# A change to a kernel

A Trainium2 kernel in Tile for eight cores. Each change is traced through the code before it is run; then its result is given, and at the end why.

## The inputs

From the reference program:

~~~python
D_MODEL = 1024
BATCH = 1
SEQ = 512
DEPTH = 2
N_MIXERS = 2
N_CONV_LAYERS = (DEPTH + 1) // 2
N_SGU_LAYERS = DEPTH // 2
CONV_WIDTH = 3
SGU_WIDTH = 2 * D_MODEL
SGU_HEADS = 8
SGU_HEAD_DIM = SGU_WIDTH // SGU_HEADS
CHUNK = 128
N_EXPERTS = 16
N_GROUPS = 4
EXPERTS_PER_GROUP = N_EXPERTS // N_GROUPS
TOP_K = 2
EXPERT_FF = D_MODEL // 2
DEEPNORM_ALPHA = (2 * DEPTH) ** 0.25
DEEPNORM_BETA = (8 * DEPTH) ** -0.25
LN_EPS = 1e-5
kernel_name = 'hybrid_conv_sgu_grouped_moe_deepnorm'
_drawn_inputs = setup_float32
def setup_float32(seed: int = 0) -> dict:
    key = jax.random.key(0)
    ks = jax.random.split(key, 20)
    f32 = jnp.float32
    D, E, F = D_MODEL, N_EXPERTS, EXPERT_FF
    nrm = lambda k, shape, scale: jax.random.normal(k, shape, f32) * scale
    return {
        'x': nrm(ks[0], (BATCH, SEQ, D), 1.0),
        'a_w_in': nrm(ks[1], (N_CONV_LAYERS, D, 3 * D), D ** -0.5),
        'a_conv_w': nrm(ks[2], (N_CONV_LAYERS, CONV_WIDTH, D), CONV_WIDTH ** -0.5),
        'a_w_out': nrm(ks[3], (N_CONV_LAYERS, D, D), D ** -0.5 * DEEPNORM_BETA),
        'b_w_in': nrm(ks[4], (N_SGU_LAYERS, D, 2 * SGU_WIDTH), D ** -0.5),
        'b_ln_g': 1.0 + nrm(ks[5], (N_SGU_LAYERS, SGU_WIDTH), 0.02),
        'b_ln_b': nrm(ks[6], (N_SGU_LAYERS, SGU_WIDTH), 0.02),
        'b_ws': nrm(ks[7], (N_SGU_LAYERS, SGU_HEADS, CHUNK, CHUNK), CHUNK ** -0.5),
        'b_bs': 1.0 + nrm(ks[8], (N_SGU_LAYERS, SGU_HEADS, CHUNK), 0.1),
        'b_w_out': nrm(ks[9], (N_SGU_LAYERS, SGU_WIDTH, D), SGU_WIDTH ** -0.5 * DEEPNORM_BETA),
        'router_w': nrm(ks[10], (D, E), D ** -0.5),
        'router_bias': nrm(ks[11], (E,), 0.01),
        'moe_w_gate': nrm(ks[12], (DEPTH, E, D, F), D ** -0.5),
        'moe_w_up': nrm(ks[13], (DEPTH, E, D, F), D ** -0.5),
        'moe_w_down': nrm(ks[14], (DEPTH, E, F, D), F ** -0.5 * DEEPNORM_BETA),
        'ln_mix_g': 1.0 + nrm(ks[15], (DEPTH, D), 0.02),
        'ln_mix_b': nrm(ks[16], (DEPTH, D), 0.02),
        'ln_ffn_g': 1.0 + nrm(ks[17], (DEPTH, D), 0.02),
        'ln_ffn_b': nrm(ks[18], (DEPTH, D), 0.02),
    }
def setup_float32(seed=0):
    import zlib
    import numpy as np
    out = dict(_drawn_inputs(seed))
    spreads = {}
    factors = {'b_ln_g': 3.956, 'b_ln_b': 5.588}
    for name, (base, spread) in spreads.items():
        noise = np.random.default_rng([zlib.crc32(name.encode()), seed]).standard_normal(out[name].shape)
        drawn = base * np.exp(spread * noise) if base else spread * noise
        out[name] = __import__('jax').numpy.asarray(drawn.astype(out[name].dtype))
    for name, factor in factors.items():
        out[name] = (out[name] * factor).astype(out[name].dtype)
    return out
def setup_inputs():
    return {k: jnp.asarray(v).astype(jnp.bfloat16) for k, v in setup_float32(0).items()}
~~~

## The kernel

This version passes the check below. Parts that the changes do not touch are left out, as marked.

~~~python
import numpy as np
import ml_dtypes
import concourse.bass as bass
from contextlib import ExitStack, contextmanager
from concourse import mybir
from concourse.kernels.custom_comms.operand import get_peer_info
from concourse.libnrt import PhysicalAddress
from concourse.replica_groups import logical_to_physical_core_id
F32 = mybir.dt.float32
I32 = mybir.dt.int32
BF = mybir.dt.bfloat16
ALU = mybir.AluOpType
ACT = mybir.ActivationFunctionType
AX = mybir.AxisListType
GROUPS = [list(range(8))]
ALPHA = 4.0 ** 0.25
EPS = 1e-5
CAP = (96, 104)
ROUNDS = (512 + min(CAP) - 1) // min(CAP) - 1
PIECES = ((0, 256), (256, 384), (384, 512))
def input_shard_spec():
    a = ("core_a", "core_b", "hbm")
    return {
        "a_conv_w": (None, None, a),
        "b_ln_g": (None, a),
        "b_ln_b": (None, a),
        "b_ws": (None, a, None, None),
        "b_bs": (None, a, None),
        "moe_w_gate": (None, a, None, None),
        "moe_w_up": (None, a, None, None),
        "moe_w_down": (None, a, None, None),
    }
def chip_first(arm):
    rank = arm.logical % 8
    phys = logical_to_physical_core_id(arm.logical - rank, arm.node_id_4)
    return rank, PhysicalAddress.from_phys(phys, node_id=arm.node_id_4)
def const_table():
    t = np.zeros((128, 4 * 128), np.float32)
    p = np.arange(128)
    t[p, p] = 1.0
    t[:, 128:256] = (p[:, None] < p[None, :])
    t[:, 256:384] = ((p[:, None] % 64) == (p[None, :] % 64)) / 1024.0
    t[:, 384:512] = p[None, :] + 1.0
    return t.astype(ml_dtypes.bfloat16)
def sel_table():
    t = np.zeros((16, 8, 128), np.float32)
    for v in range(8):
        for h in range(2):
            t[2 * v + h, v, h * 64:(h + 1) * 64] = 1.0
    return t.reshape(16, 1024).astype(ml_dtypes.bfloat16)
def kernel(tc, ins, outs):
    nc = tc.nc
    V, S, PE, G = nc.vector, nc.scalar, nc.tensor, nc.gpsimd
# ... lines 54 to 56 left out
    def after(inst, on, why="order"):
        tc.add_manual_dep(inst.ins, on.ins.name,
                          mybir.DependencyInfo(mybir.DependencyClass.Sync, mybir.DependencyReason.DATA), reason=why)
        return inst
    def follows(inst, on):
        tc.add_manual_dep(inst.ins, on.ins.name,
                          mybir.DependencyInfo(mybir.DependencyClass.NoSync, mybir.DependencyReason.DATA), reason="issue order")
    with ExitStack() as st:
        cp = st.enter_context(tc.sbuf_pool(name="consts", bufs=1))
        wk = st.enter_context(tc.sbuf_pool(name="work", bufs=1))
        sm = st.enter_context(tc.sbuf_pool(name="small", bufs=2))
        pp = st.enter_context(tc.psum_pool(name="ps", bufs=1))
        pw_ = st.enter_context(tc.psum_pool(name="warm", bufs=1))
        def bank(dt=F32, tag="bank"):
            n = 512 if dt == F32 else 1024
            return pp.tile([128, n], dt, tag=tag, name="bank", bufs=4 if tag == "bank" else 3)
        scr = pw_.tile([128, 512], F32, name="scr")
        filler = cp.tile([128, 512], BF, name="filler")
        V.memset(filler[:], 0.0)
        def warm(n, on=None):
            for i in range(n):
                m = PE.matmul(scr[:], lhsT=filler[:, 0:128], rhs=filler[:], start=True, stop=True)
                if on is not None:
                    after(m, on)
        def pulse(on, n=448):
            after(PE.matmul(scr[:, 0:n], lhsT=filler[:, 0:128], rhs=filler[:, 0:n], start=True, stop=True), on)
            return on
        dum = cp.tile([1, 1], F32, name="dum")
        def preload(func, src):
            return S.activation(out=dum[:], in_=src, func=func)
        cst = cp.tile([128, 512], BF, name="cst")
        every = [cp.tile([128, 4, 512], BF, name=f"every{h}") for h in range(2)]
        ga = cp.tile([128, 4, 2], F32, name="ga")
        gA = cp.tile([128, 8, 64], BF, name="gA")
        x2T = [cp.tile([128, 2, 2, 512], BF, name=f"x2T{f}", tag=f"x2{f}") for f in range(2)]
        xr = [cp.tile([128, 2, 1024], BF, name=f"xr{j}", tag=f"rv{j}") for j in range(2)]
        w_in = cp.tile([128, 3, 8, 128], BF, name="w_in", tag="w_in")
        wv = ins["a_w_in"][0].rearrange("(k p) (g c) -> g p k c", p=128, g=3)
        def load_x(j, eng):
            eng.dma_start(out=xr[j // 2][:, j % 2], in_=ins["x"][0, j * 128:(j + 1) * 128, :])
        def load_win(g, k0, k1):
            nc.sync.dma_start(out=w_in[:, g, k0:k1], in_=wv[g][:, k0:k1, bass.ds(pid * 128, 128)])
# ... lines 99 to 105 left out
        rows = cp.tile([16, 512], BF, name="rows")
        rw = cp.tile([128, 8, 16], BF, name="rw")
        cw = cp.tile([128, 3], BF, name="cw")
        xo = cp.tile([128, 512], BF, name="xo")
        rb = cp.tile([64, 16], BF, name="rb")
        sel8 = cp.tile([16, 8, 128], BF, name="sel8")
# ... lines 112 to 115 left out
        wsr = cp.tile([128, 128], BF, name="wsr")
# ... lines 117 to 126 left out
        grow = cp.tile([128, 256], BF, name="grow")
        bb = cp.tile([2, 256], BF, name="bb")
        sb2 = cp.tile([2, 4, 128], BF, name="sb2")
# ... lines 130 to 132 left out
        w_out = [cp.tile([128, 4, 1024], BF, name=f"w_out{q}", tag=f"so{q + 2}") for q in range(2)]
# ... lines 134 to 139 left out
        def load(t, src, on=None):
            d = nc.sync.dma_start(out=t, in_=src)
            return after(d, on) if on is not None else d
        wg, wu, wd = {}, {}, {}
        def load_gu(l, e, on):
            wg[l, e] = cp.tile([128, 8, 512], BF, name=f"wg{l}{e}", tag=f"wg{e}")
            wu[l, e] = cp.tile([128, 8, 512], BF, name=f"wu{l}{e}", tag=f"wu{e}")
            load(wg[l, e][:], ins["moe_w_gate"][l, e].rearrange("(k p) f -> p k f", p=128), on)
            load(wu[l, e][:], ins["moe_w_up"][l, e].rearrange("(k p) f -> p k f", p=128), on)
        def load_d(l, e, on):
            wd[l, e] = cp.tile([128, 4, 1024], BF, name=f"wd{l}{e}", tag=f"wd{e}")
            src = ins["moe_w_down"][l, e].rearrange("(k p) f -> p k f", p=128)
            if e == 0:
                load(wd[l, e][:], src, on)
            else:
                for o in (0, 512, 256, 768):
                    load(wd[l, e][:, :, o:o + 256], src[:, :, o:o + 256], on)
        sg_in = cp.tile([128, 2, 8, 256], BF, name="sg_in")
# ... lines 158 to 160 left out
        def load_sgin(on):
            for g in (1, 0):
                load(sg_in[:, g], sv[g][:, :, bass.ds(pid * 256, 256)], on)
        def load_sgout(on, k0, k1):
            while k0 < k1:
                q, k = divmod(k0, 4)
                if k == 0:
                    sg_out[q] = cp.tile([128, 4, 1024], BF, name=f"sg_out{q}", tag=f"so{q}")
                n = min(k1 - k0, 4 - k)
                load(sg_out[q][:, k:k + n], sov[:, k0:k0 + n], on)
                k0 += n
        with nc.allow_non_contiguous_dma(reason="small vectors"):
            nc.sync.dma_start(out=grow[:], in_=ins["b_ln_g"][0:1, :].broadcast_to([128, 256]))
            nc.sync.dma_start(out=bb[0:1], in_=ins["b_ln_b"][0:1, :])
        idb = cst[:, 0:128]
        ub = cst[:, 128:256]
        ones = cp.tile([128, 128], BF, name="ones")
        V.memset(ones[:], 1.0)
        warm(5)
        mhalf = cp.tile([128, 4], F32, name="mhalf")
        V.memset(mhalf[:], -0.5)
        onef = cp.tile([128, 128], F32, name="onef")
        V.memset(onef[:], 1.0)
        w4 = cp.tile([64, 4], F32, name="w4")
        for i in range(4):
            V.memset(w4[:, i:i + 1], float(4 - i))
        tie = cp.tile([64, 4, 4, 4], F32, name="tie")
        V.memset(tie[:], 0.0)
        for i in range(1, 4):
            V.memset(tie[:, :, i, 0:i], -1.2e-38)
        thr = cp.tile([1, 2, ROUNDS], F32, name="thr")
        for l in range(2):
            for i in range(ROUNDS):
                V.memset(thr[:, l, i:i + 1], float((i + 1) * CAP[l]))
        box = {}
        @contextmanager
        def exchanges(**named):
            with tc.collective(replica_groups=GROUPS, shared_outs=[t[:] for t in named.values()], sems=len(named)) as cc:
                box["cc"] = cc
                box["sem"] = dict(zip(named, cc.sems))
                yield
        def send(name, whole, kind, parts):
            n = 0
            for dst, src, pat, sizes in parts:
                n += box["cc"].remote_dma_broadcast_einops(dst, src, remote_sem=box["sem"][name], sizes=sizes or None, **{kind: pat})
            box["cc"].wait_inc(box["sem"][name], n, acquire=[whole])
        lnv = {}
        def ln_head(accs, logits=None):
            r = wk.tile([128, 512], F32, name="ln_r")
            junk = wk.tile([128, 512], BF, name="ln_junk")
            n = len(accs) + 1
            pst = bank()
            s12 = sm.tile([128, 2, n], F32, name=f"ln_s{n}")
            G.memset(s12[:, 0, n - 1:n], 0.0)
            G.memset(s12[:, 1, n - 1:n], EPS * 512)
            if logits is not None:
                pl, w = logits
                yT = wk.tile([128, 4, 128], F32, name="yT")
            for i, (lo, hi, p) in enumerate(accs):
                sl = slice(lo, hi)
                V.tensor_scalar(out=r[:, sl], in0=p, scalar1=1.0, scalar2=0.0, op0=ALU.mult, op1=ALU.add,
                                accum_out=s12[:, 0, i:i + 1])
                if i < n - 2:
                    S.activation(out=junk[:, sl], in_=r[:, sl], func=ACT.Square, accum_out=s12[:, 1, i:i + 1])
                else:
                    V.scalar_tensor_tensor(out=junk[:, sl], in0=r[:, sl], scalar=1.0, in1=r[:, sl], op0=ALU.mult,
                                           op1=ALU.mult, accum_out=s12[:, 1, i:i + 1])
                if logits is not None:
                    c0, c1 = lo // 128, hi // 128
                    pt = bank()
                    for c in range(c0, c1):
                        PE.transpose(pt[:, (c - c0) * 128:(c - c0 + 1) * 128], r[:, c * 128:(c + 1) * 128], idf[:])
                    S.copy(yT[:, c0:c1].rearrange("p a b -> p (a b)"), pt[:, 0:hi - lo])
            pi = PE.matmul(pst[:, 0:2 * n], lhsT=pair[:], rhs=s12[:].rearrange("p a b -> p (a b)"), start=True, stop=True)
            if logits is not None:
                for c in range(4):
                    for h in range(2):
                        box["pl"] = m = PE.matmul(pl[0:64, 0:16], lhsT=yT[:, c, h * 64:(h + 1) * 64], rhs=w[:, h, c],
                                                  start=(c == 0 and h == 0), stop=(c == 3 and h == 1))
                        if c == h == 0:
                            tc.add_manual_dep(m.ins, pi.ins.name, mybir.DependencyInfo(
                                mybir.DependencyClass.NoSync, mybir.DependencyReason.DATA), reason="statistics first")
            return r, (pst, n)
        def ln_mid(r, pst, g, keep=0, root=False):
            pst, n = pst
            mm = sm.tile([128, 2], F32, name="ln_mm")
            mi = V.tensor_reduce(out=mm[:], in_=pst[:, 0:2 * n].rearrange("p (a b) -> p a b", a=2), axis=AX.X, op=ALU.add)
            mu = mm[:, 0:1]
            box["mi"] = mi
            if keep:
                warm(keep, mi)
            nv = sm.tile([128, 1], F32, name="ln_nv")
            V.scalar_tensor_tensor(out=nv[:], in0=mu, scalar=mu, in1=mm[:, 1:2], op0=ALU.mult,
                                   op1=ALU.subtract, reverse1=True)
            rs = sm.tile([128, 1], F32, name="ln_rs")
            if root:
                rec = V.reciprocal(out=rs[:], in_=nv[:])
                S.activation(out=rs[:], in_=rs[:], func=ACT.Sqrt)
            else:
                G.tensor_tensor(out=rs[:], in0=nv[:], in1=mhalf[:, 0:1], op=ALU.pow)
            t = wk.tile([128, 512], F32, name="ln_t")
            def centre(f):
                sl = slice(f * 256, (f + 1) * 256) if root else slice(0, 512)
                return V.scalar_tensor_tensor(out=t[:, sl], in0=r[:, sl], scalar=mu, in1=g[:, sl], op0=ALU.subtract, op1=ALU.mult)
            ti = centre(0)
            if root:
                follows(ti, rec)
                box["centre"] = centre
            return mu, rs, t
        def ln_split(t, rs, b):
            y = wk.tile([128, 512], F32, name="ln_y")
            V.scalar_tensor_tensor(out=y[:], in0=t[:], scalar=rs[:], in1=b, op0=ALU.mult, op1=ALU.add)
            hi = wk.tile([128, 512], BF, name="y_hi")
            lo = wk.tile([128, 512], BF, name="y_lo")
            S.mul(hi[:], y[:], ALPHA)
            V.scalar_tensor_tensor(out=lo[:], in0=y[:], scalar=ALPHA, in1=hi[:], op0=ALU.mult, op1=ALU.subtract)
            return ((idb, hi), (idb, lo))
        def resid_into(p, lo, hi, res):
            for i, (m, y) in enumerate(res):
                PE.matmul(p, lhsT=m, rhs=y[:, lo:hi], start=(i == 0), stop=False)
        def overflow(l, nr, pos, acc):
            C = CAP[l]
            with tc.If(nr > 0):
                posr = sm.tile([128, 4, 2], F32, name="posr")
                V.tensor_scalar(out=posr[:], in0=pos[:], scalar1=float(-C), scalar2=None, op0=ALU.add)
                with tc.For_i(0, nr, 1):
                    P = wk.tile([128, 4, 2, C], BF, name="P2", tag="P")
                    Pg = wk.tile([128, 4, 2, C], BF, name="Pg2", tag="vn")
                    for j in range(4):
                        for e in range(2):
                            V.tensor_scalar(out=P[:, j, e], in0=cst[:, 384:384 + C], scalar1=posr[:, j, e:e + 1], scalar2=None, op0=ALU.is_equal)
                            V.tensor_scalar(out=Pg[:, j, e], in0=cst[:, 384:384 + C], scalar1=posr[:, j, e:e + 1],
                                            scalar2=ga[:, j, e:e + 1], op0=ALU.is_equal, op1=ALU.mult)
                    V.tensor_scalar(out=posr[:], in0=posr[:], scalar1=float(-C), scalar2=None, op0=ALU.add)
                    xg = wk.tile([128, 8, 2 * C], BF, name="xg2", tag="xg")
                    for k2 in range(4):
# ... lines 297 to 307 left out
                    PT = wk.tile([C, 2, 4, 128], BF, name="PT2", tag="tT")
                    V.tensor_copy(PT[:].rearrange("p a b c -> p (a b c)"), pT[0:C, :])
                    ys = []
                    for e in range(2):
# ... lines 312 to 315 left out
                        sg = wk.tile([C, 512], F32, name="sg2", tag="sg", bufs=2)
                        S.activation(out=sg[:], in_=pa[0:C], func=ACT.Silu)
                        hh = wk.tile([C, 512], BF, name="hh", tag="WTr")
                        V.tensor_tensor(out=hh[:], in0=pb[0:C], in1=sg[:], op=ALU.mult)
# ... lines 320 to 322 left out
                        hT = wk.tile([128, 4, C], BF, name="hT2", tag="hT", bufs=2)
                        V.tensor_copy(hT[:].rearrange("p a b -> p (a b)"), ph[:, 0:4 * C])
                        ye = wk.tile([C, 1024], BF, name=f"ye2{e}", tag=("ln_r", "yT")[e])
# ... lines 326 to 333 left out
                    for f in range(2):
                        for j in range(4):
# ... lines 336 to 338 left out
                            a = acc[f][:, j].rearrange("p a b -> p (a b)")
                            V.tensor_tensor(out=a, in0=pc[:], in1=a, op=ALU.add)
        WT = cp.tile([128, 128], BF, name="WT")
        def spatial():
            pw = bank(BF)
            seq(PE.transpose(pw[:, 0:128], wsr[:], idb))
            V.tensor_tensor(out=WT[:], in0=pw[:, 0:128], in1=uf[:], op=ALU.mult)
            def rowsum():
                pS = bank()
                seq(PE.matmul(pS[0:1, 0:128], lhsT=ones[:, 0:1], rhs=WT[:], start=True, stop=True))
                S.copy(sb2[0:1], pS[0:1, 0:128].unsqueeze(1).broadcast_to([1, 4, 128]))
            return rowsum
        def moe(accs, l):
            C = CAP[l]
            pl = bank()
            r, pst = ln_head(accs, (pl, gW[l]))
            mu, rs, t = ln_mid(r, pst, lnv[0, l][:])
            warm(5, box["pl"])
            z = sm.tile([64, 16], F32, name="z")
            V.scalar_tensor_tensor(out=z[:], in0=wsb[:, l, 0], scalar=mu[0:64, 0:1], in1=pl[0:64, 0:16], op0=ALU.mult,
                                   op1=ALU.subtract, reverse1=True)
            V.scalar_tensor_tensor(out=z[:], in0=z[:], scalar=rs[0:64], in1=wsb[:, l, 1], op0=ALU.mult, op1=ALU.add)
            yb = wk.tile([128, 512], BF, name="yb")
            tr = wk.tile([128, 512], F32, name="ln_tr")
            S.mul(tr[:, 256:512], t[:, 256:512], rs[:])
            G.tensor_tensor(out=yb[:, 256:512], in0=tr[:, 256:512], in1=lnv[1, l][:, 256:512], op=ALU.add)
            V.scalar_tensor_tensor(out=yb[:, 0:256], in0=t[:, 0:256], scalar=rs[:], in1=lnv[1, l][:, 0:256],
                                   op0=ALU.mult, op1=ALU.add)
            def share(h):
                send(f"every{h}", every[h][:], "repeat", [(every[h][:], yb[h * 64:(h + 1) * 64], "R (q j) f -> S (R q) j f", dict(q=16, j=4))])
            share(0)
            sc = sm.tile([64, 16], F32, name="sc")
            sci = S.activation(out=sc[:], in_=z[:], func=ACT.Sigmoid)
            pulse(sci)
            preload(ACT.Silu, sc[0:1, 0:1])
            ln_vec(1, (2 * l, 2 * l + 1), sci)
            bi = sm.tile([64, 4, 4], F32, name="bi")
            bi2 = bi[:].rearrange("p a b -> p (a b)")
            pulse(V.tensor_tensor(out=bi2, in0=sc[:], in1=rbf[:], op=ALU.add))
            dif = sm.tile([64, 4, 4, 4], F32, name="dif")
            cmp = sm.tile([64, 4, 4, 4], F32, name="cmp")
            rank = sm.tile([64, 4, 4], F32, name="rank")
            wsel = sm.tile([64, 4, 4], F32, name="wsel")
            gsum = sm.tile([64, 4], F32, name="gsum")
            prs = sm.tile([64, 4, 6], F32, name="prs")
            gs = sm.tile([64, 4], F32, name="gs")
            gm = sm.tile([64, 1], F32, name="gm")
            cand = sm.tile([64, 4], F32, name="cand")
            cm = sm.tile([64, 1], F32, name="cm")
            scg = sm.tile([64, 4, 4], F32, name="scg")
            last = None
            for op in (
                lambda: V.tensor_scalar(out=scg[:].rearrange("p a b -> p (a b)"), in0=sc[:], scalar1=1.2e-38, scalar2=None, op0=ALU.max),
                lambda: V.tensor_tensor(out=dif[:], in0=bi[:].unsqueeze(2).broadcast_to([64, 4, 4, 4]),
                                        in1=bi[:].unsqueeze(3).broadcast_to([64, 4, 4, 4]), op=ALU.subtract),
                lambda: V.tensor_tensor(out=prs[:, :, 0:3], in0=bi[:, :, 0:3], in1=bi[:, :, 1:4], op=ALU.add),
                lambda: V.tensor_tensor(out=cmp[:], in0=dif[:], in1=tie[:], op=ALU.is_gt),
                lambda: V.tensor_tensor(out=prs[:, :, 3:5], in0=bi[:, :, 0:2], in1=bi[:, :, 2:4], op=ALU.add),
                lambda: V.tensor_tensor(out=prs[:, :, 5:6], in0=bi[:, :, 0:1], in1=bi[:, :, 3:4], op=ALU.add),
                lambda: V.tensor_reduce(out=rank[:], in_=cmp[:], axis=AX.X, op=ALU.add),
                lambda: V.tensor_reduce(out=gs[:], in_=prs[:], axis=AX.X, op=ALU.max),
                lambda: V.scalar_tensor_tensor(out=wsel[:], in0=rank[:], scalar=1.5, in1=scg[:], op0=ALU.is_lt, op1=ALU.mult),
                lambda: V.tensor_reduce(out=gm[:], in_=gs[:], axis=AX.X, op=ALU.max),
                lambda: V.tensor_reduce(out=gsum[:], in_=wsel[:], axis=AX.X, op=ALU.add),
                lambda: V.scalar_tensor_tensor(out=cand[:], in0=gs[:], scalar=gm[:], in1=w4[:], op0=ALU.is_ge, op1=ALU.mult),
                lambda: V.reciprocal(out=gsum[:], in_=gsum[:]),
                lambda: V.tensor_reduce(out=cm[:], in_=cand[:], axis=AX.X, op=ALU.max),
                lambda: V.tensor_tensor(out=wsel[:], in0=wsel[:], in1=gsum[:].unsqueeze(2).broadcast_to([64, 4, 4]), op=ALU.mult),
            ):
                inst = op()
                if last is not None:
                    follows(inst, last[-1])
                last = (last or []) + [inst]
            for n in (2, 5, 7, 9, 11):
                pulse(last[n])
            gat = sm.tile([64, 16], F32, name="gat")
            gati = V.scalar_tensor_tensor(out=gat[:].rearrange("p (a b) -> p a b", a=4),
                                          in0=cand[:].unsqueeze(2).broadcast_to([64, 4, 4]), scalar=cm[:], in1=wsel[:],
                                          op0=ALU.is_equal, op1=ALU.mult)
            warm(1, gati)
            send("ga", ga[:], "rearrange", [(ga[:], gat[:], "R (q j) (S e) -> S (R q) j e", dict(q=16, j=4, S=8, e=2))])
            share(1)
            mk = sm.tile([128, 4, 2], BF, name="mk")
            mki = V.tensor_scalar(out=mk[:], in0=ga[:], scalar1=0.0, scalar2=None, op0=ALU.is_gt)
            ppos = bank()
            pv = ppos[:, 0:8].rearrange("p (j e) -> p j e", e=2)
            PE.matmul(pv, lhsT=ub, rhs=mk[:], start=True, stop=False)
            for j in range(3):
                PE.matmul(pv[:, j + 1:4], lhsT=ones[:], rhs=mk[:, j:j + 1].broadcast_to([128, 3 - j, 2]),
                          start=False, stop=(j == 2))
            pos = wk.tile([128, 4, 2], F32, name="pos")
            posi = V.scalar_tensor_tensor(out=pos[:], in0=pv, scalar=1.0, in1=mk[:], op0=ALU.add, op1=ALU.mult)
            pulse(posi, 512)
            pcn = bank()
            for j in range(4):
                PE.matmul(pcn[0:1, 0:2], lhsT=ones[:, 0:1], rhs=mk[:, j], start=(j == 0), stop=(j == 3))
            P = wk.tile([128, 4, 2, C], BF, name="P")
# ... lines 436 to 438 left out
            cnt = sm.tile([1, 1], F32, name="cnt")
            V.tensor_reduce(out=cnt[:], in_=pcn[0:1, 0:2], axis=AX.X, op=ALU.max)
            nrt = sm.tile([1, ROUNDS], F32, name="nrt")
            nrf = sm.tile([1, 1], F32, name="nrf")
            V.tensor_scalar(out=nrt[:], in0=thr[:, l], scalar1=cnt[:], scalar2=0.0, op0=ALU.is_lt, op1=ALU.add, accum_out=nrf[:])
            nri = sm.tile([1, 1], I32, name="nri")
            V.tensor_copy(nri[:], nrf[:])
            acc = [wk.tile([128, 4, 2, 256], BF, name=f"acc{f}", tag=("vt", "uT")[f]) for f in range(2)]
            for f in range(2):
                G.memset(acc[f][:], 0.0)
            gab = sm.tile([128, 4, 2], BF, name="gab")
# ... lines 450 to 456 left out
            xg = wk.tile([128, 8, 2 * C], BF, name="xg")
            box.pop("pe", None)
            def chunk(p, k, j):
                h, c = divmod(k, 4)
                seq(PE.matmul(p, lhsT=every[h][:, j, c * 128:(c + 1) * 128], rhs=P[:, j].rearrange("p e c -> p (e c)"),
                              start=(j == 0), stop=(j == 3)))
            def up_half(e, hk, which=(0, 1)):
                for q in which:
                    w, p = (wg, wu)[q][l, e], pgu[e][q]
                    for f in range(4):
                        for k in range(hk * 4, hk * 4 + 4):
                            seq(PE.matmul(p[:, f * C:(f + 1) * C], lhsT=w[:, k, f * 128:(f + 1) * 128],
                                          rhs=xg[:, k, e * C:(e + 1) * C], start=(f == 0 and k == 0), stop=(f == 3 and k == 7)))
# ... lines 470 to 479 left out
            PT = wk.tile([C, 2, 4, 128], BF, name="PT")
# ... lines 481 to 484 left out
            gsl = sm.tile([C, 2], F32, name="gsl")
# ... lines 486 to 502 left out
            for e in range(2):
# ... lines 504 to 507 left out
                sg = wk.tile([128, 512], F32, name="sg", bufs=2)
                sgi = S.activation(out=sg[:, 0:4 * C], in_=pgt[:, 0:4 * C], func=ACT.Silu)
                hT = wk.tile([128, 4, C], BF, name="hT", bufs=2)
                box["hT"] = V.tensor_tensor(out=hT[:].rearrange("p a b -> p (a b)"), in0=pup[:, 0:4 * C], in1=sg[:, 0:4 * C], op=ALU.mult)
                hTs.append(hT)
                if e == 0:
                    y = wk.tile([128, 512], F32, name="ln_y")
                    hi = wk.tile([128, 512], BF, name="y_hi")
                    lo = wk.tile([128, 512], BF, name="y_lo")
                    after(S.mul(y[:], t[:], rs[:]), sgi)
                    G.tensor_tensor(out=y[:], in0=y[:], in1=lnv[1, l][:], op=ALU.add)
                    res = ((idb, hi), (idb, lo))
                else:
                    after(S.mul(hi[:], y[:], ALPHA), sgi)
            ys = []
            for e in range(2):
                ye = wk.tile([C, 1024], BF, name="ye", bufs=2)
                for f in range(2):
# ... lines 526 to 531 left out
                    if f == 0:
                        yei = V.tensor_scalar(out=ye[:, 0:512], in0=py[0:C], scalar1=gsl[:, e:e + 1], scalar2=None, op0=ALU.mult)
                        if e == 0:
                            after(V.scalar_tensor_tensor(out=lo[:], in0=y[:], scalar=ALPHA, in1=hi[:], op0=ALU.mult,
                                                         op1=ALU.subtract), yei)
                    else:
                        S.mul(ye[:, 512:1024], py[0:C], gsl[:, e:e + 1])
# ... lines 539 to 541 left out
            part = cp.tile([128, 4096], BF, name="part", tag="pt")
            parts = {}
            n = 0
            for f, (lo, hi) in enumerate(PIECES):
# ... lines 546 to 548 left out
                for j0 in range(0, 4, jn):
# ... lines 550 to 552 left out
                    for j in range(j0, j0 + jn):
                        for h in range(2):
                            q = (j - j0) * 2 * w + h * w
                            if fold:
                                seq(PE.matmul(pc[:, q:q + w], lhsT=idb, rhs=av[:, j - j0, h], start=True, stop=False))
                            for e in range(2):
                                o = (lo // 256) * 512 + h * 256 + lo % 256
# ... lines 560 to 563 left out
                    if n == 1:
                        S.copy(dst.rearrange("p a b c -> p (a b c)"), pc[:])
                        G.tensor_tensor(out=dst, in0=dst, in1=av, op=ALU.add)
                    elif fold:
                        evac = S.copy(dst.rearrange("p a b c -> p (a b c)"), pc[:])
                    else:
                        V.tensor_tensor(out=dst, in0=pc[:].rearrange("p (a b c) -> p a b c", a=jn, b=2), in1=av, op=ALU.add)
                    n += 1
                send(f"recv{f}", recv[f][:], "rearrange",
                     [(recv[f][h * 64:(h + 1) * 64], parts[f][:, :, h], "R (S q) j f -> S (q j) R f", dict(S=8, q=16))
                      for h in range(2)])
            if l == 1:
                warm(2, pci)
            else:
                box["pas"] = [bank(tag="cmb") for _ in range(2)]
                for c in range(2):
                    after(PE.matmul(box["pas"][c][:], lhsT=bb[:, c * 128:(c + 1) * 128], rhs=sb2[:].rearrange("p a b -> p (a b)"),
                                    start=True, stop=False), pci)
            follows(preload(ACT.Sqrt, filler[0:1, 0:1]), evac)
            accs = []
            for f, (lo, hi) in enumerate(PIECES):
                p = bank()[:, 0:hi - lo]
                resid_into(p, lo, hi, res)
                for R in range(8):
                    m = PE.matmul(p, lhsT=idb, rhs=recv[f][:, R], start=False, stop=(R == 7))
                    if l == 0 and f == 0 and R == 0:
                        load_sgout(m, 3, 9)
# ... lines 591 to 594 left out
            for _ in range(2):
                follows(PE.matmul(scr[:], lhsT=filler[:, 0:128], rhs=filler[:], start=True, stop=True), m)
            return accs
        def out_proj(src, w, order, res):
            accs = []
            n = len(order)
            for lo, hi in ((0, 384), (384, 512)):
                po = bank(tag="cmb")[:, 0:hi - lo]
                resid_into(po, lo, hi, res)
                for i, k in enumerate(order):
                    for h in range(2):
                        lhsT, rhs = src(k), w(k)
                        m = PE.matmul(po[h * 64:(h + 1) * 64], lhsT=lhsT, rhs=rhs[:, h * 512 + lo:h * 512 + hi],
                                      start=False, stop=(i == n - 1))
                        box["po"] = m
                        if lo == 0 and i == 0 and h == 0:
                            first = m
                accs.append((lo, hi, po))
            return accs, first
        xT = cp.tile([128, 8, 512], BF, name="xT", tag="pt")
        pbch = {}
        def seq(m):
            if "pe" in box:
                follows(m, box["pe"])
            box["pe"] = m
        def flip(j):
            px = bank(BF)
            for k in range(8):
                seq(PE.transpose(px[:, k * 128:(k + 1) * 128], xr[j // 2][:, j % 2, k * 128:(k + 1) * 128], idb))
            box["flip"] = (S.copy if j == 2 else V.tensor_copy)(xT[:, :, j * 128:(j + 1) * 128], px[:].rearrange("p (k t) -> p k t", k=8))
        def proj(g, t0=0, t1=512, k0=0, k1=8):
            if g not in pbch:
                pbch[g] = bank(tag="cmb")
            for k in range(k0, k1):
                seq(PE.matmul(pbch[g][:, t0:t1], lhsT=w_in[:, g, k], rhs=xT[:, k, t0:t1], start=(k == 0), stop=(k == 7)))
        def idle(n):
            for _ in range(n):
                seq(PE.matmul(scr[:], lhsT=filler[:, 0:128], rhs=filler[:], start=True, stop=True))
        for j in range(4):
            flip(j)
            if j == 0:
                idle(2)
        idf = cp.tile([128, 128], F32, name="idf")
        follows(V.tensor_copy(idf[:], idb), box["flip"])
        pair = cp.tile([128, 128], F32, name="pair")
        V.tensor_copy(pair[:], cst[:, 256:384])
        cwf = cp.tile([128, 3], F32, name="cwf")
        follows(V.tensor_copy(cwf[:], cw[:]), box["flip"])
        dg = cp.tile([128, 3, 128], BF, name="dg")
        for k in range(3):
            V.tensor_scalar(out=dg[:, k], in0=idf[:], scalar1=cwf[:, k:k + 1], scalar2=None, op0=ALU.mult)
        a_hi = float(ml_dtypes.bfloat16(ALPHA))
        ida = cp.tile([128, 2, 128], BF, name="ida")
        V.tensor_scalar(out=ida[:, 0], in0=idf[:], scalar1=a_hi, scalar2=None, op0=ALU.mult)
        V.tensor_scalar(out=ida[:, 1], in0=idf[:], scalar1=ALPHA - a_hi, scalar2=None, op0=ALU.mult)
        uf = cp.tile([128, 128], BF, name="uf")
        V.tensor_tensor(out=uf[:], in0=ub, in1=idb, op=ALU.add)
        proj(1)
        plr = bank(BF)
        for c in range(4):
            seq(PE.transpose(plr[:, c * 16:(c + 1) * 16], rows[:, c * 128:(c + 1) * 128], idb[0:16, 0:16]))
        lnc = cp.tile([128, 4, 16], F32, name="lnc")
        V.tensor_copy(lnc[:].rearrange("p a b -> p (a b)"), plr[:, 0:64])
        rwf = cp.tile([128, 2, 4, 16], F32, name="rwf")
        V.tensor_copy(rwf[:].rearrange("p a b c -> p (a b c)"), rw[:].rearrange("p a b -> p (a b)"))
        rbf = cp.tile([64, 16], F32, name="rbf")
        follows(V.tensor_copy(rbf[:], rb[:]), box["flip"])
        gW = []
        red = cp.tile([128, 2, 2, 16], F32, name="red")
        for l in range(2):
            for n in range(2):
                w = cp.tile([128, 2, 4, 16], F32, name=f"gW{l}{n}") if n == 0 else wk.tile([128, 2, 4, 16], F32, name="bWt")
                for h in range(2):
                    row = n * 4 + l * 2 + h
                    V.tensor_tensor(out=w[:, h], in0=rwf[:, h], in1=lnc[:, :, row:row + 1].broadcast_to([128, 4, 16]), op=ALU.mult)
                V.tensor_reduce(out=red[:, l, n], in_=w[:].rearrange("p h c e -> p e (h c)"), axis=AX.X, op=ALU.add)
                if n == 0:
                    gW.append(w)
        csb = wk.tile([128, 512], F32, name="csb", tag="sg", bufs=2)
        S.copy(csb[:], pbch[1][:])
        rowsum = spatial()
        proj(2)
        rowsum()
        proj(0, 0, 512, 0, 3)
        yc = wk.tile([128, 514], BF, name="yc")
        V.memset(yc[:, 0:2], 0.0)
        V.tensor_tensor(out=yc[:, 2:514], in0=pbch[2][:], in1=csb[:], op=ALU.mult)
# ... lines 682 to 685 left out
        zsb = wk.tile([128, 512], F32, name="zsb", tag="sg", bufs=2)
        S.copy(zsb[:], pz[:])
        gT = wk.tile([128, 512], BF, name="gT")
        gTi = V.tensor_tensor(out=gT[:], in0=pbch[0][:], in1=zsb[:], op=ALU.mult)
        rva, rvb = (cp.tile([128, 8, 256], BF, name=f"recv{f}", tag=f"rv{f}") for f in range(2))
# ... lines 691 to 695 left out
        def ln_vec(l, ns, on=None):
            for n in ns:
                pb = bank(tag="cmb" if l else "bank")
                m = PE.matmul(pb[:], lhsT=sel8[:, n * 2 + l], rhs=rows[:], start=True, stop=True)
                if on is not None:
                    after(m, on)
                lnv[n, l] = cp.tile([128, 512], BF, name=f"lnv{n}{l}")
                S.copy(lnv[n, l][:], pb[:])
        load_gu(0, 0, gTi)
        ln_vec(0, range(4))
        warm(2, gTi)
        accs, _ = out_proj(lambda k: gA[:, k], lambda k: w_out[k // 4][:, k % 4], list(range(8)), ((ida[:, 0], xo), (ida[:, 1], xo)))
        prd = bank()
        follows(PE.matmul(prd[0:64, 0:64], lhsT=onef[:, 0:64], rhs=red[:].rearrange("p a b c -> p (a b c)"), start=True, stop=True), box["po"])
        wsb = cp.tile([64, 2, 2, 16], F32, name="wsb")
        V.tensor_copy(wsb[:].rearrange("p a b c -> p (a b c)"), prd[0:64, 0:64])
        accs = moe(accs, 0)
        r, pst = ln_head(accs)
        mu, rs, t = ln_mid(r, pst, lnv[2, 0][:], 5, root=True)
        yb = wk.tile([128, 512], BF, name="yb")
        yTo = [wk.tile([128, 2, 2, 64], BF, name=f"yTo{f}") for f in range(2)]
        for f in range(2):
            sl = slice(f * 256, (f + 1) * 256)
            if f:
                follows(box["centre"](1), ybi)
            ybi = V.scalar_tensor_tensor(out=yb[:, sl], in0=t[:, sl], scalar=rs[:], in1=lnv[3, 0][:, sl], op0=ALU.mult, op1=ALU.add)
            pt = bank(BF)
            for c in range(2):
# ... lines 724 to 727 left out
            send(f"x2T{f}", x2T[f][:], "repeat", [(x2T[f][:], yTo[f][:], "R p c h t -> S p c h (R t)", dict(R=8, t=64))])
        warm(5, ybi)
        ex1.close()
        sall = cp.tile([128, 8, 8], F32, name="sall")
        fin = cp.tile([128, 7, 512], BF, name="fin", tag="w_in")
        tA = [cp.tile([128, 8, 64], BF, name=f"tA{c}") for c in range(2)]
# ... lines 734 to 737 left out
        vt = wk.tile([128, 4, 256], F32, name="vt")
        sts = sm.tile([128, 4, 2], F32, name="sts")
        pvs = [bank() for _ in range(4)]
        for T in range(4):
            for c in range(2):
                for h in range(2):
                    pvi = PE.matmul(pvs[T][:, 0:256], lhsT=x2T[0][:, c, h, T * 128:(T + 1) * 128], rhs=sg_in[:, 1, h * 4 + c],
                              start=(c == 0 and h == 0), stop=False)
                    if T == c == h == 0:
                        load_sgout(pvi, 9, 13)
        for T in range(4):
            for c in range(2):
                for h in range(2):
                    vlast = PE.matmul(pvs[T][:, 0:256], lhsT=x2T[1][:, c, h, T * 128:(T + 1) * 128], rhs=sg_in[:, 1, h * 4 + 2 + c],
                              start=False, stop=(c == 1 and h == 1))
            S.activation(out=vt[:, T], in_=pvs[T][:, 0:256], func=ACT.Gelu, accum_out=sts[:, T, 0:1])
            junk = wk.tile([128, 256], F32, name="vjunk", tag="ln_junk")
            stsi = V.scalar_tensor_tensor(out=junk[:], in0=vt[:, T], scalar=1.0, in1=vt[:, T], op0=ALU.mult, op1=ALU.mult,
                                          accum_out=sts[:, T, 1:2])
        send("sall", sall[:], "repeat", [(sall[:], sts[:].rearrange("p a b -> p (a b)"), "R p f -> S p R f", None)])
        uT = wk.tile([128, 2, 512], F32, name="uT")
        for c in range(2):
# ... lines 760 to 765 left out
            if c == 0:
                load_sgout(ui, 13, 16)
            gelu = S.activation(out=uT[:, c], in_=pu[:], func=ACT.Gelu)
        stt = sm.tile([128, 4, 2], F32, name="stt")
        stti = V.tensor_reduce(out=stt[:].rearrange("p a b -> p (a b)"), in_=sall[:].rearrange("p r f -> p f r"), axis=AX.X, op=ALU.add)
        V.tensor_scalar(out=stt[:], in0=stt[:], scalar1=1.0 / 2048, scalar2=None, op0=ALU.mult)
        vv = sm.tile([128, 4, 1], F32, name="vv")
        V.tensor_tensor(out=vv[:], in0=stt[:, :, 0:1], in1=stt[:, :, 0:1], op=ALU.mult)
        vv_i = V.scalar_tensor_tensor(out=vv[:], in0=stt[:, :, 1:2], scalar=EPS, in1=vv[:], op0=ALU.add, op1=ALU.subtract)
        vr = sm.tile([128, 4, 1], F32, name="vr")
        G.tensor_tensor(out=vr[:].rearrange("p a b -> p (a b)"), in0=vv[:].rearrange("p a b -> p (a b)"), in1=mhalf[:], op=ALU.pow)
        vn = wk.tile([128, 4, 256], BF, name="vn")
        WTr = wk.tile([128, 4, 128], BF, name="WTr")
        for T in range(4):
            vni = V.scalar_tensor_tensor(out=vn[:, T], in0=vt[:, T], scalar=stt[:, T, 0:1], in1=grow[:], op0=ALU.subtract, op1=ALU.mult)
            after(vni, vv_i)
        for T in range(4):
# ... lines 783 to 786 left out
        tT = wk.tile([128, 2, 512], BF, name="tT")
        for c in range(2):
            pa = box["pas"][c]
            for T in range(4):
                PE.matmul(pa[:, T * 128:(T + 1) * 128], lhsT=vn[:, T, c * 128:(c + 1) * 128], rhs=WTr[:, T], start=False, stop=(T == 3))
            tTi = V.tensor_tensor(out=tT[:, c], in0=pa[:], in1=uT[:, c], op=ALU.mult)
            warm(2, tTi)
            send(f"tA{c}", tA[c][:], "rearrange", [(tA[c][:], tT[:, c], "R p (S t) -> S p R t", dict(S=8, t=64))])
        preload(ACT.Sigmoid, tT[0:1, 0, 0:1])
        accs, first = out_proj(lambda k: tA[k % 2][:, k // 2], lambda k: sg_out[k // 4][:, k % 4],
                               [R * 2 + c for c in range(2) for R in range(8)], res1)
        load_gu(1, 0, first)
        accs = moe(accs, 1)
        r, pst = ln_head(accs)
        mu, rs, t = ln_mid(r, pst, lnv[2, 1][:], root=True)
        yb = wk.tile([128, 512], BF, name="yb")
        for f in range(2):
            sl = slice(f * 256, (f + 1) * 256)
            if f:
                follows(box["centre"](1), ybi)
            ybi = V.scalar_tensor_tensor(out=yb[:, sl], in0=t[:, sl], scalar=rs[:], in1=lnv[3, 1][:, sl], op0=ALU.mult, op1=ALU.add)
        cc = box["cc"]
        ov = out[0].rearrange("(r t) (h f) -> h t r f", r=8, h=2)
        for arm in tc.SwitchCoreId([mybir.EngineType.Pool, mybir.EngineType.SP], n=128):
            rank, first = chip_first(arm)
            if rank:
                to = get_peer_info(arm.pa, first)
                for q in range(4):
                    sl, hp = slice(q // 2 * 256, q // 2 * 256 + 256), slice(q % 2 * 64, q % 2 * 64 + 64)
                    cc.remote_dma(fin[hp, rank - 1, sl], yb[hp, sl], remote_sem=box["sem"][f"fin{q}"],
                                  pid=to.peer_pid, routing_id=to.peer_routing_id, dma_engine_mask=to.peer_dma_mask)
            else:
# ... lines 819 to 822 left out
                for q in range(4):
                    sl, hp = slice(q // 2 * 256, q // 2 * 256 + 256), slice(q % 2 * 64, q % 2 * 64 + 64)
                    cc.wait_inc(box["sem"][f"fin{q}"], n, acquire=[fin[hp, :, sl]])
                    nc.sync.dma_start(out=ov[q % 2][:, 1:8, sl], in_=fin[hp, :, sl])
                for h in range(2):
# ... lines 828 to 830 left out
~~~

## The check

Each version is built for the chip and then run in the instruction-level simulator with its race detector on. The run must end, and the outputs must be finite and agree with the reference within bounds. A version can fail by a data race, a semaphore race, a deadlock, NaN or inf, wrong values, a read of memory that it has not written, or a refusal by the build. The simulator fills memory that was never written with NaN and refuses most reads of bytes that still belong to an earlier tile. Tile gives a tile its slot at its first write; tiles of one tag take their slots in the order in which the code first writes them, while other ready work may be reordered; a deadlock over slots is found when the kernel is built.

## Change 1, to the kernel above

~~~diff
--- before.py
+++ after.py
@@ -210,28 +210,31 @@
             junk = wk.tile([128, 512], BF, name="ln_junk")
             n = len(accs) + 1
             pst = bank()
-            s12 = sm.tile([128, 2, n], F32, name=f"ln_s{n}")
-            G.memset(s12[:, 0, n - 1:n], 0.0)
-            G.memset(s12[:, 1, n - 1:n], EPS * 512)
+            s12 = sm.tile([128, n, 2], F32, name=f"ln_s{n}")
+            G.memset(s12[:, n - 1, 0:1], 0.0)
+            G.memset(s12[:, n - 1, 1:2], EPS * 512)
+            def gather_stats(i, first=False, last=False):
+                return PE.matmul(pst[:, 0:2], lhsT=pair[:], rhs=s12[:, i], start=first, stop=last)
+            gather_stats(n - 1, first=True)
             if logits is not None:
                 pl, w = logits
                 yT = wk.tile([128, 4, 128], F32, name="yT")
             for i, (lo, hi, p) in enumerate(accs):
                 sl = slice(lo, hi)
                 V.tensor_scalar(out=r[:, sl], in0=p, scalar1=1.0, scalar2=0.0, op0=ALU.mult, op1=ALU.add,
-                                accum_out=s12[:, 0, i:i + 1])
+                                accum_out=s12[:, i, 0:1])
                 if i < n - 2:
-                    S.activation(out=junk[:, sl], in_=r[:, sl], func=ACT.Square, accum_out=s12[:, 1, i:i + 1])
+                    S.activation(out=junk[:, sl], in_=r[:, sl], func=ACT.Square, accum_out=s12[:, i, 1:2])
                 else:
                     V.scalar_tensor_tensor(out=junk[:, sl], in0=r[:, sl], scalar=1.0, in1=r[:, sl], op0=ALU.mult,
-                                           op1=ALU.mult, accum_out=s12[:, 1, i:i + 1])
+                                           op1=ALU.mult, accum_out=s12[:, i, 1:2])
+                pi = gather_stats(i, last=(i == n - 2))
                 if logits is not None:
                     c0, c1 = lo // 128, hi // 128
                     pt = bank()
                     for c in range(c0, c1):
                         PE.transpose(pt[:, (c - c0) * 128:(c - c0 + 1) * 128], r[:, c * 128:(c + 1) * 128], idf[:])
                     S.copy(yT[:, c0:c1].rearrange("p a b -> p (a b)"), pt[:, 0:hi - lo])
-            pi = PE.matmul(pst[:, 0:2 * n], lhsT=pair[:], rhs=s12[:].rearrange("p a b -> p (a b)"), start=True, stop=True)
             if logits is not None:
                 for c in range(4):
                     for h in range(2):
@@ -240,17 +243,14 @@
                         if c == h == 0:
                             tc.add_manual_dep(m.ins, pi.ins.name, mybir.DependencyInfo(
                                 mybir.DependencyClass.NoSync, mybir.DependencyReason.DATA), reason="statistics first")
-            return r, (pst, n)
+            box["pi"] = pi
+            return r, pst
         def ln_mid(r, pst, g, keep=0, root=False):
-            pst, n = pst
-            mm = sm.tile([128, 2], F32, name="ln_mm")
-            mi = V.tensor_reduce(out=mm[:], in_=pst[:, 0:2 * n].rearrange("p (a b) -> p a b", a=2), axis=AX.X, op=ALU.add)
-            mu = mm[:, 0:1]
-            box["mi"] = mi
+            mu = pst[:, 0:1]
             if keep:
-                warm(keep, mi)
+                warm(keep, box["pi"])
             nv = sm.tile([128, 1], F32, name="ln_nv")
-            V.scalar_tensor_tensor(out=nv[:], in0=mu, scalar=mu, in1=mm[:, 1:2], op0=ALU.mult,
+            V.scalar_tensor_tensor(out=nv[:], in0=mu, scalar=mu, in1=pst[:, 1:2], op0=ALU.mult,
                                    op1=ALU.subtract, reverse1=True)
             rs = sm.tile([128, 1], F32, name="ln_rs")
             if root:
~~~

### Trace

1. The diff, hunk by hunk.
 - `s12` changes shape from `[128, 2, n]` to `[128, n, 2]`, tag `ln_s{n}`, same bytes. The two `G.memset` lines now write `s12[:, n - 1, 0:1]` and `[:, n - 1, 1:2]`.
 - `gather_stats(i, first, last)` is new: a matmul into `pst[:, 0:2]` from `s12[:, i]`. It is called for `n - 1` with start, then once per piece. The single `PE.matmul(pst[:, 0:2 * n], ...)` is removed.
 - The accumulator outputs move to `s12[:, i, 0:1]` and `s12[:, i, 1:2]`.
 - `ln_head` returns `pst` alone and sets `box["pi"]`. In `ln_mid`, the tile `ln_mm`, its `tensor_reduce` and `box["mi"]` go. `mu` becomes `pst[:, 0:1]`, `warm` hangs on `box["pi"]`, and the `nv` line reads `pst[:, 1:2]` as `in1`.

2. Layout of `s12`. With three pieces (`PIECES`), n = 4: the memsets write row 3, and trips i = 0, 1, 2 write rows 0, 1, 2. With two pieces (`out_proj`), n = 3: the memsets write row 2, and the trips write rows 0 and 1. Each row is two contiguous fp32 values, and `s12[:, i]` is `[128, 2]`. Every element read by a gather has a writer earlier in the text: the memsets precede `gather_stats(n - 1, first=True)`, and both accumulating operations of trip i precede `pi = gather_stats(i, ...)`. The branch `i < n - 2` picks ScalarE for i = 0, 1 at n = 4 and for i = 0 at n = 3, as before. Unwritten bytes are not read here.

3. Accumulation flags. At n = 4 the order is row 3 with start, row 0, row 1, then row 2 with `last=(i == n - 2)`, that is i = 2. At n = 3 it is row 2 with start, row 0, then row 1 with stop. Only the first carries start, so it clears the bank's bits and overwrites columns 0:2, and the others find the bits set and add. Does a start from another group fall into this bank in between? The transposes write `pt = bank()` and the logits write `pl`, which are separate live tiles, each padded to one bank. The group stays whole.

4. Values. `pair` holds 1/1024 for p % 64 equality, so two partitions feed each output. Summing the rows in PSUM gives sum(x)/1024 in column 0 and (sum(x²) + 2 · 512 · EPS)/1024 = E[x²] + EPS in column 1. The old matmul followed by the reduction over n formed the same two numbers. The fp32 order of summation differs negligibly.

5. Bank slots. Tag `bank` has four buffers, and `pst` now takes its slot before the pieces are evacuated. After `moe`, the three `p = bank()` tiles of `accs` hold three slots; `pst` is the fourth, and `ln_head(accs)` without logits requests no `pt`. Trips 0 to 2 then drain the three pieces. Could the first gather wait for a slot whose release waits for it? Only an older tile, such as a combine `pc`, could hold that slot, and its evacuation does not depend on `pst`. Inside `moe`, the pieces come from `bank(tag="cmb")`, and the order on `bank` is `pst`, `pt`, `pt`, `pl`: four at most. In the l = 0 call, `prd` is older and is read by `V.tensor_copy(wsb...)` before the call. No cycle forms.

6. Longer life of `pst`. `mu` is now read by `centre(0)`, by `centre(1)` through `box["centre"]`, and by the `z` line. In the final layer-norm paths, `pst` is held until `centre(1)`, while `pt = bank(BF)` for f = 0 takes one of the three slots released by `accs`. For f = 1, `centre(1)` is first in the text and does not need the new `pt`. In `moe`, `ppos` follows the reads of `mu` in `z` and `t`. These reads are tracked tile accesses, so the slot is not reused under them.

7. Ordering on PE. The gathers sit between transposes. The gather of trip i waits for VectorE or ScalarE sums of piece i; those wait for `accs`, whose matmuls are earlier. The NoSync edge on the first logits matmul names the last `pi`, which is earlier in text and on the same engine. `warm(keep, box["pi"])` names a PE instruction from the same `ln_head`; `scr` is another pool's bank. Nothing waits backwards. The printed lines have no other reader of `box["mi"]`; lines left out, such as 591 to 594, could have one and are not used for the verdict.

8. Operand legality of the moved reads, one at a time.
 - `centre`: `in0=r[:, sl]` in SBUF, `scalar=mu` in PSUM, `in1=g[:, sl]` in SBUF. There is no PSUM tensor input, only a pointer scalar. Legal.
 - `z`: `in0=wsb[:, l, 0]` in SBUF, `scalar=mu[0:64, 0:1]` in PSUM, `in1=pl[0:64, 0:16]` in PSUM. One PSUM tensor input. The page "PSUM — Partial Sum Buffer" of the Trainium skill says that pointer scalars do not count toward the limit. Legal.
 - The GpSimd `pow` reads `nv` and `mhalf`, both in SBUF, so GpSimd never touches PSUM.
 - `nv`: `in0=mu`, `scalar=mu`, `in1=pst[:, 1:2]`. Here `mu` is `pst[:, 0:1]`, so both tensor inputs are PSUM operands.

9. Does the `nv` line stay within the engine's limit? The same page states that a VectorE instruction may take at most one tensor input from PSUM, and that with two the chip reads the second as zeros without an error. This instruction is not one of the match pairs that the page exempts. Before the change, `mm` in SBUF held both values, and only the `tensor_reduce` read PSUM, with a single input. The convolution path keeps to the same limit: `S.copy(csb[:], pbch[1][:])` precedes the product with `pbch[2]`, and `S.copy(zsb[:], pz[:])` precedes the product with `pbch[0]`. The suspicion is not closed by any line: `ln_mid` runs four times, each time with this operand pair.

10. Consequence. If a check of operands exists at the build, it meets this instruction on the first `ln_mid` trace and refuses it. If none exists and the limit is modelled as zeros, `in1` is 0 and `reverse1` gives 0 - mu², which is zero or negative. The `pow` with -0.5 then yields NaN or inf, and so does the root path. If the simulator reads both operands faithfully, nv = E[x²] + EPS - mu² and the results match. The Trainium skill does not say that a builder tests this.

11. Remaining hazards. PE writes of `pst` against VectorE reads of it: the reads depend on the last gather, which completes after the earlier ones since matmuls complete in order. A bank conflict is closed by Tile's bank-level dependencies. There is no semaphore change and no SBUF growth, since `ln_mm` disappears.

12. Weighing. The accumulation, slots, ordering and values hold. The one fault is the `nv` instruction with two PSUM tensor inputs, which does not depend on the schedule and would be met first, at the build. The forecast is a refusal for an operand combination that the hardware does not allow. NaN is the next likely form, and a pass remains possible only if neither build nor simulator enforces the limit.

Verdict before the run: the build refuses it (chance of passing: 23 in 100).

### Result

The version was refused by the build.

~~~text
ValueError: I-438: both tensor inputs of this Vector instruction are in PSUM, and the engine takes the second as zeros. Copy one of them to SBUF first
I-438 was traced at kernel.py:298
~~~

## Trying a fix

Steps 8 and 9 already found this fault. The I-438 message, traced at kernel.py:298, names the `nv` instruction: `in0=mu` is `pst[:, 0:1]` and `in1` is `pst[:, 1:2]`, both in PSUM. One of the two tensor inputs has to come from SBUF; the pointer scalar may stay.

~~~diff
--- before.py
+++ after.py
@@ -251,5 +251,7 @@
                 warm(keep, box["pi"])
             nv = sm.tile([128, 1], F32, name="ln_nv")
-            V.scalar_tensor_tensor(out=nv[:], in0=mu, scalar=mu, in1=pst[:, 1:2], op0=ALU.mult,
+            ms = sm.tile([128, 1], F32, name="ln_ms")
+            V.tensor_copy(ms[:], pst[:, 1:2])
+            V.scalar_tensor_tensor(out=nv[:], in0=mu, scalar=mu, in1=ms[:], op0=ALU.mult,
                                    op1=ALU.subtract, reverse1=True)
             rs = sm.tile([128, 1], F32, name="ln_rs")
~~~

With `ms` in SBUF, the `nv` line has one PSUM tensor input, `mu`, and its arithmetic is unchanged. The `z` line and `centre` each stay within one. The new tag `ln_ms` takes no more SBUF than the removed `ln_mm`. The remaining risk is the longer hold of `pst` on tag `bank` with four buffers, above all in `moe` and around left-out lines, where a slot deadlock or a changed order could show. That risk looks moderate to small. Chance of passing: 77 in 100.

The patched version passed the check.

The run confirms that the copy into `ms` removes the refused pair and that slots, order and values hold in the simulator; the patched version was not run on a chip. The message prints only a line number, which does not match the numbering of the diffs, where the line for `nv` is 253. That line is identified by its operands, as the only rewritten instruction with two PSUM tensor inputs, and by the pass once one of them is in SBUF. The patch cures the fault and adds no manual ordering edge. It gives up one direct PSUM read, since `pst[:, 1:2]` passes through SBUF again, while `mu` stays in PSUM. The printed lines show no other place to mend.

## Why change 1 failed

The page "PSUM — Partial Sum Buffer" of the Trainium skill gives the rule: a VectorE instruction may take at most one tensor input from PSUM, and the second is read as zeros. Pointer scalars do not count. Before the change, the `tensor_reduce`, with a single PSUM input, first put both sums into `mm` in SBUF, which protected the line for `nv`.

On a chip. The build refuses this version, so no program exists and nothing reaches a chip.

The trace in hindsight. The forecast of a refusal was right, and by the right cause. Step 8 decided it by listing the operands one at a time, and step 9 set them against the limit. Step 10 left open whether the build tests this pair; the message settles that it does, so its branches with zeros or faithful reads never arise. Step 5 guessed at an older `pc` holding a slot, and step 7 touched left-out lines without resting on them. The slot, ordering and accumulation findings could not be tested on the refused version. The patched version keeps the early gathers and the long-lived `pst`, and it passed the check, so the check found no second fault behind the refusal.

To carry over. When a change drops an SBUF copy and lets VectorE read matmul results in PSUM directly, list each rewritten instruction's tensor inputs by memory and count those in PSUM, leaving pointer scalars out of the count.
